# A change to a kernel

A Trainium2 kernel in raw Bass. Each change is traced through the code before it is run; then its result is given, and at the end why.

## The inputs

From the reference program:

~~~python
D_MODEL = 1024
BATCH = 1
SEQ = 512
DEPTH = 2
GRID_W = 64
CTX_LEN = 256
ATTN_HEADS = 4
ATTN_HEAD_DIM = 64
ATTN_V_DIM = 2 * ATTN_HEAD_DIM
ATTN_WIDTH = ATTN_HEADS * ATTN_V_DIM
QK_WIDTH = ATTN_HEADS * 2 * ATTN_HEAD_DIM
POOL_WINDOWS = (2, 4, 8, 16)
POOL_WIDTH = D_MODEL // 4
POOL_GROUP = POOL_WIDTH // len(POOL_WINDOWS)
CONV_WIDTH = D_MODEL // 4
CONV_KERNEL = 31
CONV_PAD = CONV_KERNEL // 2
MIX_WIDTH = ATTN_WIDTH + POOL_WIDTH + CONV_WIDTH
IN_WIDTH = 2 * QK_WIDTH + ATTN_WIDTH + POOL_WIDTH + 2 * CONV_WIDTH
SPLITS = (QK_WIDTH, 2 * QK_WIDTH, 2 * QK_WIDTH + ATTN_WIDTH,
          2 * QK_WIDTH + ATTN_WIDTH + POOL_WIDTH,
          2 * QK_WIDTH + ATTN_WIDTH + POOL_WIDTH + CONV_WIDTH)
FFN_HIDDEN = ((8 * D_MODEL + 3 * 256 - 1) // (3 * 256)) * 256
ROPE_THETA = 10000.0
EPS = 1e-6
BLOCK_Q = 128
DEPTH_2 = 1
V_HEAD_DIM = 128
QK_NOPE_DIM = 128
QK_ROPE_DIM = 64
Q_LORA_RANK = 256
KV_LORA_RANK = 256
MLA_HEADS = D_MODEL // (2 * V_HEAD_DIM)
def setup_inputs(seed=0):
    out = dict(first_inputs(seed))
    for name, value in second_inputs(seed + 1).items():
        if name != "x":
            out[name + "_2"] = value
    return out
def setup_inputs(seed=0):
    import zlib
    import numpy as np
    out = dict(_drawn_inputs(seed))
    spreads = {}
    factors = {'b_mod': 3.061,
     'norm1_g': 8.0,
     'q_norm_g': 8.0,
     'k_norm_g': 8.0,
     'lambda_q1': 6.71,
     'lambda_k1': 8.0,
     'lambda_q2': 27.064,
     'lambda_k2': 2.846,
     'subln_g': 46.277,
     'pool_scale': 8.0,
     'conv_dw_b': 64.0,
     'conv_ln_g': 64.0,
     'conv_ln_b': 64.0,
     'norm2_g': 6.446,
     'ctx_2': 6.376,
     'c_ctx_2': 2.701,
     'b_mod_2': 2.929,
     'g_norm_mix_2': 4.187,
     'g_norm_ffn_2': 16.298,
     'g_q_norm_2': 24.841,
     'w_uq_2': 3.503,
     'g_kv_norm_2': 24.499,
     'lb_fwd_2': 8.0,
     'lb_bwd_2': 8.0,
     'g_hgrn_norm_2': 44.445}
    for name, (base, spread) in spreads.items():
        noise = np.random.default_rng([zlib.crc32(name.encode()), seed]).standard_normal(out[name].shape)
        drawn = base * np.exp(spread * noise) if base else spread * noise
        out[name] = __import__('jax').numpy.asarray(drawn.astype(out[name].dtype))
    for name, factor in factors.items():
        out[name] = (out[name] * factor).astype(out[name].dtype)
    return out
~~~

## The kernel

This version passes the check below. Parts that the changes do not touch are left out, as marked.

~~~python
import math
from contextlib import ExitStack
import numpy as np
import concourse.bass as bass
from concourse import mybir
F32 = mybir.dt.float32
F32R = mybir.dt.float32r
I32 = mybir.dt.int32
ALU = mybir.AluOpType
ACT = mybir.ActivationFunctionType
AXX = mybir.AxisListType.X
P = 128
D = 1024
KD = D // P
LAT, CTX = 512, 256
TOK = LAT + CTX
# ... lines 17 to 22 left out
PAD = TAPS // 2
# ... lines 24 to 26 left out
POOL_LAT, POOL_CTX = WPAD, 3 * WPAD + LAT
CONV_W = PAD + LAT + PAD + CTX + PAD
CONV_LAT, CONV_CTX = PAD, 2 * PAD + LAT
HID = 2816
GROUPS = (6, 6, 6, 4)
MODN = 6 * D // 256
# ... lines 33 to 40 left out
C_ID, C_ONE, C_BLK, C_SWA, C_SWB, C_MF, C_MB, C_INVI, C_INVE, C_EPS, C_N = (
# ... lines 42 to 78 left out
def program(nc, a, out, layers=3):
    n_in = (10, 10, 14)
    base_in, base_out, base_ffn = [], [], []
# ... lines 82 to 89 left out
    parts = [[(0, LAT), (LAT, CTX)] if t == TOK else [(0, LAT)] for t in tok_all]
    units = []
    for l in range(3):
# ... lines 93 to 97 left out
        units.append(us)
    unit_base = [0, len(units[0]), len(units[0]) + len(units[1])]
    comps = (2, 2, 1)
# ... lines 101 to 120 stand in the diff
    w_out = [a["w_out"][0], a["w_out"][1], a["w_out_2"][0]]
    w_gate = [a["w_ffn_in"][0][:, 0:HID], a["w_ffn_in"][1][:, 0:HID], a["w_gate_2"][0]]
    w_up = [a["w_ffn_in"][0][:, HID:2 * HID], a["w_ffn_in"][1][:, HID:2 * HID], a["w_up_2"][0]]
# ... lines 124 to 138 left out
    def in_width(l, b):
        return sum(w for _, w in in_pieces(l, b))
    ctx = ExitStack()
    with ctx:
        def sb(name, shape, dt=F32, scope=ctx):
            return scope.enter_context(nc.sbuf_tensor(name, shape, dt))
        def sem(name):
            return ctx.enter_context(nc.semaphore(name))
        const = sb("const", [P, C_N])
        rot = sb("rot", [P, 2, TOK])
        col_a = sb("col_a", [P, A_ROWS])
        col_b = sb("col_b", [P, P])
        col_c = sb("col_c", [64, 8])
        cond = sb("cond", [P, 2, KD, 2])
        lam = sb("lam", [P, 2])
        lam_exp = sb("lam_exp", [P, 4])
        lam_prod = sb("lam_prod", [64, 4])
# ... lines 156 to 163 stand in the diff
        w_hi = sb("w_hi", [P, 2, 2048], F32R)
        w_lo = sb("w_lo", [P, 2, 2048], F32R)
        pool_wt = sb("pool_wt", [P, 2, P])
        mod_w = sb("mod_w", [P, 2, 2048])
# ... lines 168 to 177 left out
        h_hi = sb("h_hi", [P, KD, TOK], F32R)
# ... lines 179 to 194 left out
        h_lo = sb("h_lo", [P, KD, TOK], F32R)
# ... lines 196 to 210 left out
            v_nat = sb("v_nat", [P, TOK // P, 512], F32, s)
# ... lines 212 to 233 left out
        v_l = v_h
# ... lines 235 to 244 left out
        ps = ctx.enter_context(nc.psum_tensor("ps", [P, 4096], F32))
        ident = const[:, C_ID:C_ID + P]
        ones = const[:, C_ONE:C_ONE + P]
        eps = const[:, C_EPS:C_EPS + 1]
        const_in, vec_in, x_in_done, rot_in = sem("const_in"), sem("vec_in"), sem("x_in_done"), sem("rot_in")
        vec_t, cols_ready, cond_ready = sem("vec_t"), sem("cols_ready"), sem("cond_ready")
        lam_mul, lam_sum, lam_e = sem("lam_mul"), sem("lam_sum"), sem("lam_e")
# ... lines 252 to 258 stand in the diff
        n_sq, n_ss, n_std, n_xg, n_hi, n_h = (sem("n_sq"), sem("n_ss"), sem("n_std"), sem("n_xg"), sem("n_hi"),
                                              sem("n_h"))
        conv_sg = sem("conv_sg")
        p_sq, p_qg, p_ps, p_std, p_done = sem("p_sq"), sem("p_qg"), sem("p_ps"), sem("p_std"), sem("p_done")
        at_s, at_max, at_exp, at_a = sem("at_s"), sem("at_max"), sem("at_exp"), sem("at_a")
        at_t, at_copied, at_pv, at_saved = sem("at_t"), sem("at_copied"), sem("at_pv"), sem("at_saved")
        pad_ready, pool_ready = sem("pad_ready"), sem("pool_ready")
        m_sq, m_ss, m_std, m_o, m_hi, m_lo = (sem("m_sq"), sem("m_ss"), sem("m_std"), sem("m_o"), sem("m_hi"),
                                              sem("m_lo"))
# ... lines 268 to 280 left out
        uq_in, g_silu, m_f, ctx2_landed = sem("uq_in"), sem("g_silu"), sem("m_f"), sem("ctx2_landed")
        act_step, dve_step, pool_step = sem("act_step"), sem("dve_step"), sem("pool_step")
        o_t, o_copied, stored = sem("o_t"), sem("o_copied"), sem("stored")
        block = ctx.enter_context(nc.Block())
        def ffn_blocks(l):
            b, g0 = base_ffn[l], 0
            for g in GROUPS:
# ... lines 288 to 293 stand in the diff
        q_scale = 1.0 / math.sqrt(192)
        @block.sync
        def _(sp):
            sp.dma_start(const[:, :], a["const"]).then_inc(const_in, 16)
# ... lines 298 to 309 left out
            for name, r in (("q_norm_g", B_QG), ("k_norm_g", B_KG)):
                for half in range(2):
                    sp.dma_start(vec_b[r:r + 2, 64 * half:64 * half + 64], a[name]).then_inc(vec_in, 16)
            for i, name in enumerate(("lambda_q1", "lambda_k1", "lambda_q2", "lambda_k2")):
                sp.dma_start(vec_c[2 * i:2 * i + 2, :], a[name]).then_inc(vec_in, 16)
            sp.dma_start(x_in[:, 0:4, :], a["x"][0].rearrange("(t p) d -> p t d", p=P)).then_inc(x_in_done, 16)
            sp.dma_start(x_in[:, 4:6, :], a["ctx"][0].rearrange("(t p) d -> p t d", p=P)).then_inc(x_in_done, 16)
            def load_mod(m):
# ... lines 318 to 324 stand in the diff
                sp.dma_start(mod_bias[0:1, i % 2, :], b_mod[l][cols].rearrange("(o n) -> o n", o=1)
                             ).then_inc(mod_landed[i % 2], 16)
            def load_in(l, b):
                n = base_in[l] + b
                s = n % 2
                if n >= 2:
                    sp.wait_ge(lo_ready, n - 1)
                w = in_width(l, b)
                to = raw[:, s, 0:KD * w].rearrange("p (k n) -> p k n", n=w)
                pieces = in_pieces(l, b)
                at = 0
                for first, width in pieces:
                    src = w_in[l][:, first:first + width].rearrange("(k p) n -> p k n", p=P)
                    if len(pieces) == 2:
                        sp.dma_start(to[:, :, at:at + width], src).then_inc(w_landed[s], 16)
                    else:
                        sp.dma_start(to[:, 0:4, :], src[:, 0:4, :]).then_inc(w_landed[s], 16)
                        sp.dma_start(to[:, 4:8, :], src[:, 4:8, :]).then_inc(w_landed[s], 16)
                    at += width
            def load_cols(n, s, weights, cols, k):
                sp.wait_ge(lo_ready, n - 1)
                to = raw[:, s, 0:k * 256].rearrange("p (k n) -> p k n", n=256)
# ... lines 347 to 352 stand in the diff
            for l in range(layers):
# ... lines 354 to 361 stand in the diff
                    else:
                        sp.wait_ge(pw_ps, 2 * l)
                    for g in range(4):
                        half = 64 * (g % 2)
# ... lines 366 to 372 stand in the diff
                    for k in range(2):
                        src = a["w_uq_2"][0][k * P:(k + 1) * P, :].rearrange("p (h n) -> p h n", h=HEADS)
                        sp.dma_start(w_uq[:, k, 0:512].rearrange("p (h n) -> p h n", h=HEADS), src[:, :, 0:P]).then_inc(uq_in, 16)
                        sp.dma_start(w_uq[:, k, 512:768].rearrange("p (h n) -> p h n", h=HEADS), src[:, :, P:192]
                                     ).then_inc(uq_in, 16)
                        sp.dma_start(w_ukv[:, k, :], a["w_ukv_2"][0][k * P:(k + 1) * P, :]).then_inc(uq_in, 16)
# ... lines 379 to 384 stand in the diff
                            sp.wait_ge(lo_ready, i * 2 + (b_up + s - 1))
                            to = raw[:, s, :].rearrange("p (k n) -> p k n", n=256)
                            cols = bass.ds(i * 256 + (g0 + s) * P, P)
                            for half, weights in ((0, w_gate[l]), (128, w_up[l])):
# ... lines 389 to 394 stand in the diff
                                      bass.ds(i * 512 + 256 * s, 256), g)
            for t in range(4):
                sp.wait_ge(o_copied, 2 * t + 2)
                sp.dma_start(out[0, t * P:(t + 1) * P, :], y_out[:, t, :]).then_inc(stored, 16)
            sp.wait_ge(stored, 64)
# ... lines 400 to 406 stand in the diff
                if u >= 1:
                    pe.wait_ge(at_copied, unit_base[l] + u)
                for k in range(us[u]["nk"] // P):
                    ins = pe.transpose(ps[:, 2048 + P * k:2048 + P * k + P], probs[:, u % 2, 0, P * k:P * k + P], ident)
                ins.then_inc(at_t, 1)
            def times_v(u):
                if not us[u]["last"]:
                    return
                j, nk = pv_number(l, u), us[u]["nk"] // P
                pe.wait_ge(at_copied, unit_base[l] + u + 1)
                if j > pv_base[l]:
                    pe.wait_ge(at_saved, j)
                gw = us[u]["gw"]
                for k in range(nk):
                    ins = pe.matmul(ps[:, 3072:3072 + gw], values(us[u]["k0"] // P + k, us[u]["h"]), probs_t[:, k, 0:gw],
                                    start=(k == 0), stop=(k == nk - 1))
                ins.then_inc(at_pv, 1)
            for u, v in enumerate(us):
                for c in range(nc_):
                    if u >= 1:
                        pe.wait_ge(at_exp, comp_base[l] + nc_ * (u - 1) + c + 1)
                    pieces = [(0, 256)] if v["nk"] == CTX else [(0, 512), (512, 256)]
                    terms = scores(v, c)
                    for k0, kw in pieces:
                        for j, (q, keys) in enumerate(terms):
# ... lines 432 to 446 stand in the diff
        def attention_act(act, l, output):
            us, nc_ = units[l], comps[l]
# ... lines 449 to 470 left out
                    save(u - 2)
# ... lines 472 to 478 stand in the diff
                e0, sm = probs[:, u % 2, 0, 0:nk], small[:, u % 2, :]
                dve.wait_ge(at_exp, comp_base[l] + nc_ * (u + 1))
                link(dve.reciprocal(sm[:, 4:4 + nc_], sm[:, 2:2 + nc_]))
                if nc_ == 2:
                    e1 = probs[:, u % 2, 1, 0:nk]
                    link(dve.tensor_scalar(e1, e1, sm[:, 5:6], lam[:, l:l + 1], ALU.mult, ALU.mult))
                    ins = dve.scalar_tensor_tensor(e0, e0, sm[:, 4:5], e1, ALU.mult, ALU.subtract)
                else:
                    ins = dve.tensor_scalar(e0, e0, sm[:, 4:5], None, ALU.mult)
                ins.then_inc(at_a, 1)
            done = 0
            for u, v in enumerate(us):
                for c in range(nc_):
# ... lines 492 to 500 stand in the diff
                        background(j)
# ... lines 502 to 509 stand in the diff
        def block_floats(n):
            for l in range(3):
                if n < base_out[l]:
# ... lines 513 to 523 left out
        def spans(width):
            return [(0, LAT), (LAT, CTX)] if width == TOK else [(0, LAT)]
        ORDER = [list(range(NCH_LAT, NCH)) + list(range(NCH_LAT)),
                 list(range(NCH - 1, NCH_LAT - 1, -1)) + list(range(NCH_LAT - 1, -1, -1))]
        STATE = [5, 6, 7, 0, 1, 2, 3, 4, 5, 6, 7]
        def state_at(c):
            return 1024 * (c % 2) + P * (c // 2)
        def last_layer_pe(pe, products, products_nat, block_ready):
# ... lines 532 to 610 left out
            for h in range(HEADS):
# ... lines 612 to 615 left out
                for k in range(2):
                    for t0, tw in spans(TOK):
                        at = 1024 * h + t0
# ... lines 619 to 621 left out
            for t in range(TOK // P):
                pe.wait_ge(l_taken, 7 + t)
                for k in range(2):
                    cols = w_ukv[:, k, :].rearrange("p (h n) -> p h n", n=256)[:, :, P:256]
# ... lines 626 to 628 left out
            pe.wait_ge(l_taken, 16)
            def scores(u, c):
# ... lines 631 to 637 stand in the diff
                    pe.wait_ge(m_std, 8 + h - 1)
                pe.matmul(ps[:, 1024 * (h % 2):1024 * (h % 2) + LAT], ones, mix_sq[:, h % 2, :], start=True, stop=True
                          ).then_inc(m_ss, 1)
        def last_layer_act(act, next_hi, split_hi):
            act.wait_ge(lb_diff, 1)
            act.activation(lb[:, :, 0, :], lb[:, :, 1, :], ACT.Sigmoid).then_inc(lb_ready, 1)
            for b in range(14):
                n = base_in[2] + b
                next_hi(n)
                at = 2048 * (n % 2)
# ... lines 648 to 723 left out
        def last_layer_dve(dve, link):
# ... lines 725 to 749 left out
            for h in range(HEADS):
                for d in range(2):
# ... lines 752 to 781 left out
                    for j, c in enumerate(ORDER[d][:-1]):
# ... lines 783 to 786 left out
                        else:
                            frm = g_state[:, P * STATE[j - 1]:P * STATE[j - 1] + P]
# ... lines 789 to 804 left out
            dve.tensor_tensor(kpe[:, :], kpe[:, :], l_tmp[:, 0:TOK], ALU.add).then_inc(l_norm, 1)
            for j in range(2):
                dve.wait_ge(l_up, 7 + j)
                dve.wait_ge(l_norm, 4)
                link(dve.tensor_tensor(l_tmp[:, 0:LAT], ps[:, 2048 + 1024 * j:2048 + 1024 * j + LAT], rot[:, 1, 0:LAT], ALU.mult))
                link(dve.tensor_tensor(q_rope[:, j, :], q_rope[:, j, :], rot[:, 0, 0:LAT], ALU.mult))
# ... lines 811 to 817 stand in the diff
                                  ).then_inc(m_lo, 1)
            for h in range(HEADS):
                dve.wait_ge(m_std, 8 + h + 1)
                link(dve.reciprocal(mix_root[:, h % 2, :], mix_root[:, h % 2, :]))
                dve.scalar_tensor_tensor(hq[:, h, :], hq[:, h, :], col_a[:, A_GHN:A_GHN + 1], mix_root[:, h % 2, :],
                                         ALU.mult, ALU.mult).then_inc(m_o, 1)
# ... lines 824 to 833 left out
        def _(pool):
# ... lines 835 to 838 left out
            steps = [0]
            def link(ins):
# ... lines 841 to 846 stand in the diff
                    split_lo(base_in[l] + b, b, block_floats(base_in[l] + b))
                if l < 2:
                    if l == 0:
                        pool.wait_ge(xt_done, XT_STEPS)
                    else:
                        pool.wait_ge(gemm_done, base_in[l])
# ... lines 853 to 865 left out
                if l < 2:
# ... lines 867 to 870 left out
                    def add(to, frm, t, lo, hi, shift_a, shift_b):
# ... lines 872 to 895 left out
        def _(act):
# ... lines 897 to 930 left out
            for l in range(layers):
# ... lines 932 to 946 left out
                else:
                    for b in range(10):
                        n = base_in[l] + b
# ... lines 950 to 955 stand in the diff
                                                     ACT.Copy)
                            ins.then_inc(psum_free[n % 2], 1)
                        if b >= 8:
                            act.activation(conv_acc[:, b - 8, 0:T], ps[:, bank + 1024:bank + 1024 + T], ACT.Sigmoid
                                           ).then_inc(conv_sg, 1)
# ... lines 961 to 1048 left out
        def _(dve):
            steps = [0]
            def link(ins):
                steps[0] += 1
                ins.then_inc(dve_step, 1)
                dve.wait_ge(dve_step, steps[0])
            def mod_step(m, before):
# ... lines 1056 to 1062 stand in the diff
                                    ps[:, 3840:3844].rearrange("p (e c) -> p e c", c=2)).then_inc(mod_saved, 1)
                if m:
                    dve.tensor_copy(mod_row[:, mod_at[m] % 2, :], ps[0:2, 3584:3840]).then_inc(mod_copied, 1)
            def mod_list(ms):
                for m, before in zip(ms + [None], [None] + ms):
                    mod_step(m, before)
            def norm(ni, gain, mods_needed):
                T = norm_tokens(ni)
                l, which = ni // 2, ni % 2
                if ni < 6:
                    dve.wait_ge(mod_saved, mods_needed)
                    link(dve.scalar_tensor_tensor(gscale[:, :, :], modc[:, l % 2, 24 * which + 8:24 * which + 16, :], 1.0,
                                                  col_a[:, gain:gain + KD].unsqueeze(2).to_broadcast([P, KD, 2]),
                                                  ALU.add, ALU.mult))
                dve.wait_ge(n_std, ni + 1)
                link(dve.reciprocal(rstd[:, 0:T], rstd[:, 0:T]))
                def low(m):
                    dve.wait_ge(n_hi, KD * ni + m + 1)
                    for c, (t0, tw) in enumerate(spans(T)):
# ... lines 1082 to 1096 left out
                    if m >= 1:
                        low(m - 1)
# ... lines 1099 to 1104 stand in the diff
                    for c, (t0, tw) in enumerate(sp_):
                        xt = x[:, bass.ds(pair * 4 + (2 * s + t), 1), t0:t0 + tw].squeeze(1)
                        gate = modc_flat[:, bass.ds(pair * 8 + (96 * (l % 2) + 2 * (chunk + 2 * s + t) + c), 1)]
                        at = 2048 * s + 1024 * t + t0
                        ins = dve.scalar_tensor_tensor(xt, ps[:, at:at + tw], gate, xt, ALU.mult, ALU.add)
                ins.then_inc(psum_free[s], 1)
# ... lines 1111 to 1128 left out
            dve.wait_ge(lam_e, 1)
            for l in range(2):
# ... lines 1131 to 1136 stand in the diff
                    for s in range(4):
                        tt, half = s // 2, s % 2
# ... lines 1139 to 1141 left out
                                        ).then_inc(x_ready, 1)
                norm(2 * l, (A_N1, A_N1 + 8, A_GM)[l], (8, 48, 72)[l])
# ... lines 1144 to 1153 stand in the diff
                        elif b < 8:
                            dve.wait_ge(pad_ready, 2 * l + 2)
                            for t0, tw in parts[l]:
                                at = POOL_CTX if t0 else POOL_LAT
# ... lines 1158 to 1164 stand in the diff
                                                        conv_acc[:, b - 8, t0:t0 + tw], ALU.mult)
                        ins.then_inc(psum_free[n % 2], 1)
# ... lines 1167 to 1193 left out
                    width = CONV_W - 2 * PAD if l == 0 else LAT
                    def conv_tap(j):
                        k, t = j // 2, j % 2
                        w = col_b[:, 62 * l + 2 * k + t:62 * l + 2 * k + t + 1]
                        frm, acc = u_conv[:, t, k:k + width], conv_acc[:, t, 0:width]
# ... lines 1199 to 1201 left out
                        else:
                            dve.wait_ge(c_acc, 2 * TAPS * l + j - 1)
                            ins = dve.scalar_tensor_tensor(acc, frm, w, acc, ALU.mult, ALU.add)
# ... lines 1205 to 1211 stand in the diff
                            for t0, tw in parts[l]:
                                at = POOL_CTX if t0 else POOL_LAT
# ... lines 1214 to 1245 left out
                        ins.then_inc(c_yn, 1)
                    for t in range(2):
# ... lines 1248 to 1262 stand in the diff
                            tile = bass.ds(i * 2 + s, 1)
# ... lines 1264 to 1271 left out
        def _(pe):
            def mod_step(m, before):
                if before:
                    pe.wait_ge(mod_copied, mod_at[before] + 1)
                    for e in range(2):
                        ins = pe.matmul(ps[:, 3840 + 2 * e:3842 + 2 * e], mod_row[:, mod_at[before] % 2, P * e:P * e + P],
                                        ident[0:2, 0:2], start=True, stop=True)
                    if not m:
                        ins.then_inc(mod_cols, 1)
                if m:
                    l, j = m
                    i = mod_at[m]
                    if i and not before:
                        pe.wait_ge(mod_saved, i)
                    pe.wait_ge(mod_landed[i % 2], 32 * (i // 2 + 1))
                    for k in range(KD):
                        pe.matmul(ps[0:2, 3584:3840], cond[:, l // 2, k, :], mod_w[:, i % 2, 256 * k:256 * k + 256],
                                  start=(k == 0), stop=False)
                    pe.matmul(ps[0:2, 3584:3840], ones[0:1, 0:2], mod_bias[0:1, i % 2, :], start=False, stop=True
                              ).then_inc(mod_sum, 1)
# ... lines 1292 to 1294 left out
            def norm(ni, next_block):
                pe.wait_ge(psum_free[0], next_block // 2) if next_block else None
                T = norm_tokens(ni)
                for m in range(KD):
                    pe.wait_ge(n_sq, KD * ni + m + 1)
# ... lines 1300 to 1308 stand in the diff
                    m = cols.stop - cols.start
                    for k in range(k_tiles):
                        if t == 0 and k_ready:
                            k_ready(k)
                        for j, (w, v) in enumerate(((wh, hi), (wh, lo), (wl, hi))):
                            for t0, tw in sp_:
# ... lines 1315 to 1322 stand in the diff
                    for k in range(KD):
# ... lines 1324 to 1329 stand in the diff
                if used is not None:
                    pe.wait_ge(psum_free[s], used)
# ... lines 1332 to 1349 left out
            for l in range(layers):
# ... lines 1351 to 1364 left out
                else:
                    for b in range(10):
                        n = base_in[l] + b
# ... lines 1368 to 1376 stand in the diff
                        w = T if i < 4 else TOK
# ... lines 1378 to 1388 left out
                    pe.wait_ge(p_done, 8 * l + 8)
# ... lines 1390 to 1396 stand in the diff
                        return ins
                    for h in range(HEADS):
# ... lines 1399 to 1401 left out
                        over(ones, lambda t0, tw: qk[:, 4 + h % 2, t0:t0 + tw], 1024 * (h % 2)).then_inc(m_ss, 1)
# ... lines 1403 to 1416 left out
                    pe.wait_ge(m_lo, 8 * l + 5)
                    for t in range(2):
                        pe.wait_ge(c_sq, 2 * l + t + 1)
                        ins = over(ones, lambda t0, tw: qk[:, 4 + t, t0:t0 + tw], 2048, t == 0, t == 1)
# ... lines 1421 to 1440 stand in the diff
                            block_ready(n, s, i + b_down // 2)
                            products(s, g, 256, parts[l], hid_hi, hid_lo,
                                     (lambda k: pe.wait_ge(f_lo, f_base(l, g0) + k + 1)) if s == 0 else None)
# ... lines 1444 to 1448 left out
            for t in range(8):
                if t >= 2:
                    pe.wait_ge(o_copied, t - 1)
                for k in range(4):
                    at = 1024 + 512 * (t % 2) + P * k
# ... lines 1454 to 1476 left out
~~~

## The check

Each version is built for the chip and then run in the instruction-level simulator with its race detector on. The run must end, and the outputs must be finite and agree with the reference within bounds. A version can fail by a data race, a semaphore race, a deadlock, NaN or inf, wrong values, a read of memory that it has not written, or a refusal by the build. The simulator fills memory that was never written with NaN and refuses most reads of bytes that still belong to an earlier tile.

## Change 1, to the kernel above

~~~diff
--- before.py
+++ after.py
@@ -101,20 +101,29 @@
     comp_base = [0, 2 * unit_base[1], 2 * unit_base[2]]
     pv_base = [0, 8, 12]
     mods_first = [(0, j) for j in range(8)]
-    mods_in = [[(0, j) for j in range(8, MODN)] + [(1, j) for j in range(MODN)], [(2, j) for j in range(MODN)], []]
-    if layers == 1:
-        mods_in[0] = mods_in[0][:16]
-    if layers == 2:
-        mods_in[1] = []
-    mod_at = {}
-    for m in mods_first + mods_in[0] + mods_in[1]:
-        mod_at[m] = len(mod_at)
-    mod_lists = [ms[-1] for ms in [mods_first] + mods_in if ms]
-    def unit_mods(l, u):
-        steps = list(zip(mods_in[l] + [None], [None] + mods_in[l])) if mods_in[l] else []
-        k = len(units[l])
-        mine = steps[u * len(steps) // k:(u + 1) * len(steps) // k]
-        return mine[:1], mine[1:]
+    mods_with = {}
+    todo = [(0, j) for j in range(8, MODN)]
+    for b, k in ((1, 2), (2, 2), (3, 2), (4, 2), (5, 2), (6, 1), (7, 1), (8, 2), (9, 2)):
+        mods_with[base_in[0] + b], todo = todo[:k], todo[k:]
+    if layers > 1:
+        for b in range(4):
+            mods_with[base_out[0] + b] = [(1, 2 * b), (1, 2 * b + 1)]
+    todo = [(2, j) for j in range(8)] if layers > 2 else []
+    for b, k in ((1, 1), (2, 2), (3, 2), (4, 2), (5, 1)):
+        mods_with[base_in[1] + b], todo = todo[:k], todo[k:]
+    straight = [(n, m) for n, ms in sorted(mods_with.items()) for m in ms]
+    mod_order = mods_first + [m for n, m in straight if n < base_ffn[0]]
+    mod_order += [(1, j) for j in range(8, MODN)] if layers > 1 else []
+    mod_order += [m for n, m in straight if n >= base_ffn[0]]
+    mod_order += [(2, j) for j in range(8, MODN)] if layers > 2 else []
+    mod_at = {m: i for i, m in enumerate(mod_order)}
+    def mod_both(m):
+        return m[0] == 0 or m[1] < 8
+    mod_block = {m: n for n, m in straight}
+    mod_ops = [0]
+    for m in mod_order:
+        mod_ops.append(mod_ops[-1] + (0 if m in mods_first else 2 * KD if mod_both(m) else KD))
+    FFN_MODS = {0: 8, GROUPS[0]: 8 + GROUPS[0], HID // P - GROUPS[3]: MODN - GROUPS[3]}
     w_mod = [a["w_mod"][0], a["w_mod"][1], a["w_mod_2"][0]]
     b_mod = [a["b_mod"][0], a["b_mod"][1], a["b_mod_2"][0]]
     w_in = [a["w_in"][0], a["w_in"][1], a["w_in_2"][0]]
@@ -156,8 +165,9 @@
         gsub = sb("gsub", [P, 2])
         modc = sb("modc", [P, 2, 48, 2])
         gscale = sb("gscale", [P, KD, 2])
-        mod_row = sb("mod_row", [2, 2, 256])
-        mod_bias = sb("mod_bias", [1, 2, 256])
+        mod_bias = sb("mod_bias", [P, 2, 256])
+        mod_ctx = sb("mod_ctx", [P, 2, 256])
+        mod_row = mod_ctx[0:2, :, :]
         small = sb("small", [P, 2, 8])
         x = sb("x", [P, KD, TOK])
         raw = sb("raw", [P, 2, 2048])
@@ -252,7 +262,7 @@
         xt_done, x_ready = sem("xt_done"), sem("x_ready")
         mod_landed = [sem("mod_landed0"), sem("mod_landed1")]
         mod_sum, mod_copied, mod_cols = sem("mod_sum"), sem("mod_copied"), sem("mod_cols")
-        mod_saved, gs_ready = sem("mod_saved"), sem("gs_ready")
+        mod_saved, mod_mul, bias_clear = sem("mod_saved"), sem("mod_mul"), sem("bias_clear")
         w_landed = [sem("w_landed0"), sem("w_landed1")]
         hi_ready, lo_ready, gemm_done = sem("hi_ready"), sem("lo_ready"), sem("gemm_done")
         psum_free = [sem("psum_free0"), sem("psum_free1")]
@@ -288,6 +298,20 @@
                 yield b, b + g, g0, g
                 b += g + 4
                 g0 += g
+        def ffn_mods(l, g0):
+            return l + 1 < layers and g0 in FFN_MODS
+        def mod_part(ring, part, both):
+            if part and both:
+                return mod_ctx[:, ring, :]
+            return mod_w[:, ring, 1024 * part:1024 * part + 256]
+        MOD_AT = 1792
+        def mod_save(copy, n):
+            ms = mods_with.get(n, [])
+            if ms:
+                l, j = ms[0]
+                at = 2048 * (n % 2) + MOD_AT
+                copy(modc[:, l % 2, 2 * j:2 * (j + len(ms)), :],
+                     ps[:, at:at + 4 * len(ms)].rearrange("p (e c) -> p e c", c=2)).then_inc(mod_saved, len(ms))
         def f_base(l, g0):
             return l * (HID // P) + g0
         ED = 2 * HEADS
@@ -318,7 +342,13 @@
                 l, j = m
                 i = mod_at[m]
                 if i >= 2:
-                    sp.wait_ge(mod_sum, i - 1)
+                    before = mod_order[i - 2]
+                    if before in mods_first:
+                        sp.wait_ge(mod_sum, i - 1)
+                    elif before in mod_block:
+                        sp.wait_ge(gemm_done, mod_block[before] + 1)
+                    else:
+                        sp.wait_ge(gemm_done, base_in[before[0]])
                 cols = slice(256 * j, 256 * j + 256)
                 sp.dma_start(mod_w[:, i % 2, :].rearrange("p (k n) -> p k n", n=256),
                              w_mod[l][:, cols].rearrange("(k p) n -> p k n", p=P)).then_inc(mod_landed[i % 2], 16)
@@ -347,6 +377,7 @@
                 src = weights[:, cols].rearrange("(k p) n -> p k n", p=P)
                 sp.dma_start(to[:, 0:k // 2, :], src[:, 0:k // 2, :]).then_inc(w_landed[s], 16)
                 sp.dma_start(to[:, k // 2:k, :], src[:, k // 2:k, :]).then_inc(w_landed[s], 16)
+            sp.wait_ge(bias_clear, 1)
             for m in mods_first:
                 load_mod(m)
             sp.dma_start(rot[:, :, :], a["rot_a"]).then_inc(rot_in, 16)
@@ -354,8 +385,11 @@
                 if l == 2:
                     sp.wait_ge(gemm_done, base_in[2])
                     sp.dma_start(ctx2_in[:, :, :], a["ctx_2"][0].rearrange("(t p) d -> p t d", p=P)).then_inc(ctx2_landed, 16)
-                for b in range(n_in[l]):
-                    load_in(l, b)
+                for b in range(n_in[l] + 1):
+                    if b < n_in[l]:
+                        load_in(l, b)
+                    for m in mods_with.get(base_in[l] + b - 1, []):
+                        load_mod(m)
                 if l < 2:
                     if l == 0:
                         sp.wait_ge(pad_ready, 1)
@@ -366,7 +400,7 @@
                         sp.dma_start(pool_wt[half:half + 64, g // 2, half:half + 64], a["pool_w"][l][g]).then_inc(pw_in, 16)
                 for b in range(2):
                     load_cols(base_out[l] + b, b, w_out[l], slice(256 * b, 256 * b + 256), KD)
-                for m in mods_in[l]:
+                for m in mods_with.get(base_out[l], []):
                     load_mod(m)
                 if l == 2:
                     sp.wait_ge(g_o, ED)
@@ -379,6 +413,11 @@
                     sp.dma_start(rot[:, :, :], a["rot_b"]).then_inc(rot_in, 16)
                 for b in range(2, 4):
                     load_cols(base_out[l] + b, b % 2, w_out[l], slice(256 * b, 256 * b + 256), KD)
+                for b in range(1, 4):
+                    for m in mods_with.get(base_out[l] + b, []):
+                        load_mod(m)
+                if base_out[l] + 3 in mods_with:
+                    sp.wait_ge(gemm_done, base_ffn[l])
                 for b_up, b_down, g0, g in ffn_blocks(l):
                     with sp.Fori(0, g // 2) as i:
                         for s in range(2):
@@ -389,6 +428,15 @@
                                 sp.dma_start(to[:, :, half:half + 128],
                                              weights[:, cols].rearrange("(k p) n -> p k n", p=P)
                                              ).then_inc(w_landed[s], 16)
+                            if ffn_mods(l, g0):
+                                j = FFN_MODS[g0]
+                                sp.wait_ge(gemm_done, i * 2 + (b_up + s - 1))
+                                cols = bass.ds(i * 512 + 256 * (j + s), 256)
+                                sp.dma_start(mod_w[:, s, :].rearrange("p (k n) -> p k n", n=256),
+                                             w_mod[l + 1][:, cols].rearrange("(k p) n -> p k n", p=P)
+                                             ).then_inc(mod_landed[s], 16)
+                                sp.dma_start(mod_bias[0:1, s, :], b_mod[l + 1][cols].rearrange("(o n) -> o n", o=1)
+                                             ).then_inc(mod_landed[s], 16)
                     with sp.Fori(0, 2) as i:
                         for s in range(2):
                             load_cols(i * 2 + (b_down + s), s, w_down[l][g0 * P:(g0 + g) * P, :],
@@ -400,7 +448,7 @@
         mix_f = v_nat[:, 0:3, :].rearrange("p a b -> p (a b)").rearrange("p (s t) -> p s t", t=TOK)
         def pv_number(l, u):
             return pv_base[l] + sum(v["last"] for v in units[l][:u])
-        def attention_pe(pe, l, scores, values, mod_step):
+        def attention_pe(pe, l, scores, values):
             us, nc_ = units[l], comps[l]
             def turn(u):
                 pe.wait_ge(at_a, unit_base[l] + u + 1)
@@ -432,15 +480,10 @@
                             ins = pe.matmul(ps[:, 1024 * c + k0:1024 * c + k0 + kw], q, keys(v["k0"] + k0, kw),
                                             start=(j == 0), stop=(j == len(terms) - 1))
                     ins.then_inc(at_s, 1)
-                early, late = unit_mods(l, u)
-                for m, before in early:
-                    mod_step(m, before)
                 if u >= 2:
                     times_v(u - 2)
                 if u >= 1:
                     turn(u - 1)
-                for m, before in late:
-                    mod_step(m, before)
             times_v(len(us) - 2)
             turn(len(us) - 1)
             times_v(len(us) - 1)
@@ -472,7 +515,7 @@
             save(len(us) - 2)
             copy_turned(len(us) - 1)
             save(len(us) - 1)
-        def attention_dve(dve, l, link, mod_step, background):
+        def attention_dve(dve, l, link, background):
             us, nc_ = units[l], comps[l]
             def combine(u):
                 nk = us[u]["nk"]
@@ -492,9 +535,6 @@
                     dve.wait_ge(at_s, comp_base[l] + nc_ * u + c + 1)
                     dve.tensor_reduce(small[:, u % 2, c:c + 1], ps[:, 1024 * c:1024 * c + v["nk"]], AXX, ALU.max, negate=True
                                       ).then_inc(at_max, 1)
-                early, late = unit_mods(l, u)
-                for m, before in early:
-                    mod_step(m, before)
                 if background:
                     upto = (u + 1) * 2 * TAPS // len(us)
                     for j in range(done, upto):
@@ -502,8 +542,6 @@
                     done = upto
                 if u >= 1:
                     combine(u - 1)
-                for m, before in late:
-                    mod_step(m, before)
             combine(len(us) - 1)
         vec_dmas = 14 + 3 + 2 + 1 + 4 + 4
         XT_STEPS = 12
@@ -631,7 +669,7 @@
                 half = slice(64 * (u["h"] % 2), 64 * (u["h"] % 2) + 64)
                 return [(q_nope[:, u["h"], u["q"]:u["q"] + P], lambda k0, kw: k_nope[:, u["h"], k0:k0 + kw]),
                         (q_rope[half, u["h"] // 2, u["q"]:u["q"] + P], lambda k0, kw: kpe[half, k0:k0 + kw])]
-            attention_pe(pe, 2, scores, lambda kt, h: v_l[:, kt, h * P:h * P + P], None)
+            attention_pe(pe, 2, scores, lambda kt, h: v_l[:, kt, h * P:h * P + P])
             for h in range(HEADS):
                 pe.wait_ge(m_sq, 8 + h + 1)
                 if h >= 2:
@@ -811,7 +849,7 @@
                 ins = dve.tensor_tensor(q_rope[:, j, :], q_rope[:, j, :], l_tmp[:, 0:LAT], ALU.add)
                 ins.then_inc(l_turned, 1)
                 dve.wait_ge(l_turned, j + 1)
-            attention_dve(dve, 2, link, None, None)
+            attention_dve(dve, 2, link, None)
             for h in range(HEADS):
                 dve.wait_ge(m_hi, 16 + h + 1)
                 dve.tensor_tensor(h_lo[:, h, 0:LAT], o_mla[:, h, :], h_hi[:, h, 0:LAT].bitcast(F32), ALU.subtract
@@ -841,6 +879,7 @@
                 steps[0] += 1
                 ins.then_inc(pool_step, 1)
                 pool.wait_ge(pool_step, steps[0])
+            pool.memset(mod_bias[:, :, :], 0.0).then_inc(bias_clear, 1)
             pool.memset(pool_wt[:, :, :], 0.0).then_inc(pad_ready, 1)
             for l in range(layers):
                 for b in range(2):
@@ -950,6 +989,7 @@
                         next_hi(n)
                         bank = 2048 * (n % 2)
                         if b < 4:
+                            mod_save(lambda to, frm: act.activation(to, frm, ACT.Copy), n)
                             w = T if b < 2 else TOK
                             for t in range(2):
                                 ins = act.activation(qk[:, 2 * b + t, 0:w], ps[:, bank + 1024 * t:bank + 1024 * t + w],
@@ -1056,7 +1096,7 @@
                 if m:
                     dve.wait_ge(mod_sum, mod_at[m] + 1)
                 else:
-                    dve.wait_ge(mod_cols, mod_lists.index(before) + 1)
+                    dve.wait_ge(mod_cols, 1)
                 if before:
                     l, j = before
                     dve.tensor_copy(modc[:, l % 2, 2 * j:2 * j + 2, :],
@@ -1099,6 +1139,30 @@
                 if ni < 6:
                     low(KD - 1)
             modc_flat = modc[:, :, :, :].rearrange("p a b c -> p (a b c)")
+            modc_lat = modc[:, :, :, 0:1].rearrange("p a b c -> p (a b) c")
+            def mod_multiply(layer, both, ring, landed, base):
+                dve.wait_ge(mod_landed[ring], landed)
+                for step in range(2 * KD if both else KD):
+                    part = 1 - step % 2 if both else step % 2
+                    tile = step // 2 if both else KD // 2 * part + step // 2
+                    c = part if both else 0
+                    w, to = mod_w[:, ring, 256 * tile:256 * tile + 256], mod_part(ring, part, both)
+                    by = cond[:, layer // 2, tile, c:c + 1]
+                    if step >= 2:
+                        dve.wait_ge(mod_mul, base + (step - 1))
+                    elif step == 1 and both:
+                        dve.wait_ge(mod_mul, base + 1)
+                    if step >= 2:
+                        ins = dve.scalar_tensor_tensor(to, w, by, to, ALU.mult, ALU.add)
+                    elif both or step == 0:
+                        ins = dve.scalar_tensor_tensor(to, w, by, mod_bias[:, ring, :], ALU.mult, ALU.add)
+                    else:
+                        ins = dve.tensor_scalar(to, w, by, None, ALU.mult)
+                    ins.then_inc(mod_mul, 1)
+            def mods_multiply(n):
+                for m in mods_with.get(n, []):
+                    i = mod_at[m]
+                    mod_multiply(m[0], mod_both(m), i % 2, 32 * (i // 2 + 1), mod_ops[i])
             def add_to_x(pair, n0, s, l, chunk, sp_):
                 dve.wait_ge(gemm_done, pair * 2 + (n0 + 1))
                 for t in range(2):
@@ -1131,6 +1195,7 @@
                 link(dve.scalar_tensor_tensor(lam[:, l:l + 1], lam_exp[:, l:l + 1], LAMBDA_INIT[l],
                                               lam_exp[:, 2 + l:3 + l], ALU.add, ALU.subtract))
             mod_list(mods_first)
+            dve.wait_ge(cond_ready, 4)
             for l in range(layers):
                 T = tok_all[l]
                 if l == 2:
@@ -1144,10 +1209,16 @@
                 if l == 2:
                     last_layer_dve(dve, link)
                 else:
-                    for b in range(4, 10):
+                    for b in range(10):
                         n = base_in[l] + b
                         bank = 2048 * (n % 2)
+                        mods_multiply(n)
+                        if b < 4:
+                            continue
                         dve.wait_ge(gemm_done, n + 1)
+                        if b >= 8:
+                            dve.wait_ge(conv_sg, 2 * l + b - 7)
+                        mod_save(dve.tensor_copy, n)
                         if b < 6:
                             ins = dve.tensor_copy(v_nat[:, :, 256 * (b - 4):256 * (b - 3)],
                                                   ps[:, bank:bank + 1536].rearrange("p (t n) -> p t n", n=256))
@@ -1158,7 +1229,6 @@
                                 ins = dve.tensor_copy(u_pool[:, b - 6, at:at + tw], ps[:, bank + t0:bank + t0 + tw])
                         else:
                             dve.wait_ge(pad_ready, 2 * l + 3)
-                            dve.wait_ge(conv_sg, 2 * l + b - 7)
                             for t0, tw in parts[l]:
                                 at = CONV_CTX if t0 else CONV_LAT
                                 ins = dve.tensor_tensor(u_conv[:, b - 8, at:at + tw], ps[:, bank + t0:bank + t0 + tw],
@@ -1205,7 +1275,8 @@
                         ins.then_inc(c_acc, 1)
                     for s in range(2):
                         dve.wait_ge(psum_free[s], base_out[l] // 2)
-                    attention_dve(dve, l, link, mod_step, conv_tap)
+                    attention_dve(dve, l, link, conv_tap)
+                    mods_multiply(base_out[l])
                     dve.wait_ge(pool_ready, l + 1)
                     for t in range(2):
                         for win, rows in ((win_s, slice(0, 64)), (win_t, slice(64, 128))):
@@ -1248,15 +1319,27 @@
                         dve.wait_ge(m_hi, 8 * l + 7 + t)
                         dve.tensor_tensor(h_lo[:, 6 + t, 0:T], mix_f[:, t, 0:T], h_hi[:, 6 + t, 0:T].bitcast(F32),
                                           ALU.subtract).then_inc(m_lo, 1)
-                with dve.Fori(0, 2) as i:
-                    for s in range(2):
-                        add_to_x(i, base_out[l] + s, s, l, 16, parts[l])
+                for b in range(4):
+                    if b >= 1:
+                        mods_multiply(base_out[l] + b)
+                    dve.wait_ge(gemm_done, base_out[l] + b + 1)
+                    mod_save(dve.tensor_copy, base_out[l] + b)
+                    add_to_x(b // 2, base_out[l] + b % 2, b % 2, l, 16, parts[l])
                 norm(2 * l + 1, (A_N2, A_N2 + 8, A_GF)[l], (24, 48, 72)[l])
                 for b_up, b_down, g0, g in ffn_blocks(l):
                     with dve.Fori(0, g // 2) as i:
                         for s in range(2):
                             f = i * 2 + (f_base(l, g0) + s)
+                            if ffn_mods(l, g0):
+                                j = FFN_MODS[g0]
+                                m = mod_at[l + 1, j]
+                                mod_multiply(l + 1, False, s, i * 32 + 32 * (m // 2 + 1),
+                                             i * (2 * KD) + (mod_ops[m] + s * KD))
                             dve.wait_ge(f_silu, f + 1)
+                            if ffn_mods(l, g0):
+                                dve.tensor_copy(modc_lat[:, bass.ds(i * 4 + (48 * ((l + 1) % 2) + 2 * (j + s)), 2), :],
+                                                ps[:, 2048 * s + MOD_AT:2048 * s + MOD_AT + 2].unsqueeze(2)
+                                                ).then_inc(mod_saved, 1)
                             dve.tensor_tensor(ffn_h[:, s, 0:T], ffn_sg[:, s, 0:T], ps[:, 2048 * s + 1024:2048 * s + 1024 + T],
                                               ALU.mult).then_inc(psum_free[s], 1)
                             dve.wait_ge(f_hi, f + 1)
@@ -1300,9 +1383,27 @@
                     for t0, tw in spans(T):
                         ins = pe.matmul(ps[:, t0:t0 + tw], ones, sq[:, m % 2, t0:t0 + tw], start=(m == 0), stop=(m == KD - 1))
                     ins.then_inc(n_ss, 1)
+            def mod_part_sum(s, k, ring, both):
+                at = 2048 * s + MOD_AT + 4 * k
+                for e in range(2):
+                    for part in range(2):
+                        to = at + 2 * e + part if both else at + e
+                        ins = pe.matmul(ps[:, to:to + 1], mod_part(ring, part, both)[:, P * e:P * e + P], ones[:, 0:1],
+                                        start=(both or part == 0), stop=(both or part == 1))
+                return ins
+            def mods_sum(n):
+                ms = mods_with.get(n, [])
+                if not ms:
+                    return None
+                def run():
+                    for k, m in enumerate(ms):
+                        pe.wait_ge(mod_mul, mod_ops[mod_at[m] + 1])
+                        ins = mod_part_sum(n % 2, k, mod_at[m] % 2, mod_both(m))
+                    return ins
+                return run
             def views(s, k, w):
                 return [t[:, s, 0:k * w].rearrange("p (k n) -> p k n", n=w) for t in (w_hi, w_lo)]
-            def products(s, k_tiles, width, sp_, hi, lo, k_ready=None):
+            def products(s, k_tiles, width, sp_, hi, lo, k_ready=None, then=None):
                 wh, wl = views(s, k_tiles, width)
                 for t in range((width + P - 1) // P):
                     cols = slice(t * P, min(width, t * P + P))
@@ -1315,8 +1416,10 @@
                                 at = 2048 * s + 1024 * t + t0
                                 ins = pe.matmul(ps[0:m, at:at + tw], w[:, k, cols], v[:, k, t0:t0 + tw],
                                                 start=(k == 0 and j == 0), stop=(k == k_tiles - 1 and j == 2))
+                if then:
+                    ins = then()
                 ins.then_inc(gemm_done, 1)
-            def products_nat(s, width, tiles):
+            def products_nat(s, width, tiles, then=None):
                 wh, wl = views(s, KD, width)
                 for t in range(tiles):
                     rows = slice(t * P, t * P + P)
@@ -1324,6 +1427,8 @@
                         for j, (w, v) in enumerate(((wh, h_hi), (wh, h_lo), (wl, h_hi))):
                             ins = pe.matmul(ps[:, 2048 * s + width * t:2048 * s + width * (t + 1)], v[:, k, rows],
                                             w[:, k, :], start=(k == 0 and j == 0), stop=(k == KD - 1 and j == 2))
+                if then:
+                    ins = then()
                 ins.then_inc(gemm_done, 1)
             def block_ready(n, s, used):
                 pe.wait_ge(lo_ready, n + 1)
@@ -1368,9 +1473,10 @@
                         block_ready(n, n % 2, n // 2 if n >= 2 else None)
                         kr = (lambda k: pe.wait_ge(n_h, KD * 2 * l + k + 1)) if b == 0 else None
                         if 4 <= b < 6:
-                            products_nat(n % 2, 256, TOK // P)
+                            products_nat(n % 2, 256, TOK // P, mods_sum(n))
                         else:
-                            products(n % 2, KD, in_width(l, b), spans(TOK if b in (2, 3) else T), h_hi, h_lo, kr)
+                            products(n % 2, KD, in_width(l, b), spans(TOK if b in (2, 3) else T), h_hi, h_lo, kr,
+                                     mods_sum(n))
                     for s in range(2):
                         pe.wait_ge(psum_free[s], base_out[l] // 2)
                     for i in range(8):
@@ -1390,7 +1496,7 @@
                     def scores(u, c):
                         return [(qk[64 * c:64 * c + 64, u["h"], u["q"]:u["q"] + P],
                                  lambda k0, kw: qk[64 * c:64 * c + 64, 4 + u["h"], k0:k0 + kw])]
-                    attention_pe(pe, l, scores, lambda kt, h: v_nat[:, kt, h * P:h * P + P], mod_step)
+                    attention_pe(pe, l, scores, lambda kt, h: v_nat[:, kt, h * P:h * P + P])
                     def over(lhs, src, at, first=True, last=True):
                         for t0, tw in parts[l]:
                             ins = pe.matmul(ps[:, at + t0:at + t0 + tw], lhs, src(t0, tw), start=first, stop=last)
@@ -1421,20 +1527,26 @@
                     ins.then_inc(c_ss, 1)
                     pe.wait_ge(m_lo, 8 * l + 6)
                     pe.wait_ge(c_yc, 2 * l + 2)
-                with pe.Fori(0, 2) as i:
-                    for s in range(2):
-                        n = i * 2 + (base_out[l] + s)
-                        block_ready(n, s, i + base_out[l] // 2)
-                        products(s, KD, 256, parts[l], h_hi, h_lo,
-                                 (lambda k: pe.wait_ge(m_lo, 8 * l + k + 1)) if s == 0 else None)
+                for b in range(4):
+                    n = base_out[l] + b
+                    block_ready(n, n % 2, n // 2)
+                    products(n % 2, KD, 256, parts[l], h_hi, h_lo,
+                             (lambda k: pe.wait_ge(m_lo, 8 * l + k + 1)) if b == 0 else None, mods_sum(n))
                 norm(2 * l + 1, base_ffn[l])
                 for b_up, b_down, g0, g in ffn_blocks(l):
+                    def mods_at(i, s):
+                        def run():
+                            m = mod_at[l + 1, FFN_MODS[g0]]
+                            pe.wait_ge(mod_mul, i * (2 * KD) + (mod_ops[m] + (s + 1) * KD))
+                            return mod_part_sum(s, 0, s, False)
+                        return run
                     with pe.Fori(0, g // 2) as i:
                         for s in range(2):
                             n = i * 2 + (b_up + s)
                             block_ready(n, s, i + b_up // 2)
                             products(s, KD, 256, parts[l], h_hi, h_lo,
-                                     (lambda k: pe.wait_ge(n_h, KD * (2 * l + 1) + k + 1)) if s == 0 else None)
+                                     (lambda k: pe.wait_ge(n_h, KD * (2 * l + 1) + k + 1)) if s == 0 else None,
+                                     mods_at(i, s) if ffn_mods(l, g0) else None)
                     with pe.Fori(0, 2) as i:
                         for s in range(2):
                             n = i * 2 + (b_down + s)
~~~

### Trace

1. The hunks, in order.
   - Tables: `mods_with`, `mod_order`, `mod_at`, `mod_ops`, `mod_both` and `FFN_MODS` replace the per-unit lists.
   - SBUF: `mod_bias` grows to 128 partitions, `mod_ctx` is new, and `mod_row` becomes its rows 0:2.
   - Semaphores: `mod_mul` and `bias_clear` arrive; `gs_ready` goes.
   - Helpers: `mod_part`, and `mod_save` reading `ps` at column 1792 of a slot.
   - SP: new waits in `load_mod`, loads moved beside the blocks, loads inside the FFN `Fori`.
   - Attention: the mod steps leave PE and DVE.
   - Pool: a memset of `mod_bias`.
   - ACT: saves for b < 4.
   - DVE: `mod_multiply`, saves, the `conv_sg` wait moved up, the out loop unrolled.
   - PE: `mod_part_sum`, a `then` argument on both product routines, the out loop unrolled.

2. Do the tables cover every mod once? Layer 0 takes j = 8..23 in blocks 1..9: 2+2+2+2+2+1+1+2+2 = 16. Layer 1 takes j = 0..7 in the four out blocks. FFN groups g0 = 0, 6, 18 start at j = 8, 14, 20 with 6, 6, 4 mods, 16 in all. Layer 2 takes 1+2+2+2+1 = 8, then 16. The order runs 0..7, 8..31, 32..47, 48..55, 56..71, so `(1, 8)` and `(2, 8)` have even indices 32 and 56, and ring `s` agrees with index parity in the `Fori`.

3. Is a ring overwritten too early? Index 8 follows 6, and `sp.wait_ge(mod_sum, 7)` covers its matmuls. Index 10 follows 8 in block 1, and gets `gemm_done` >= 2, which the last sum of block 1 raises. Index 32 follows 30 in the last out block, covered by `sp.wait_ge(gemm_done, base_ffn[l])`. A middle FFN trip for block n waits for n-1 completed blocks, so block n-2, the last user of ring s, is done. Index 48 waits for `base_in[1]`. Since `mod_multiply` starts with the `mod_landed` wait, `mod_ctx` reuse is ordered behind the same PE reads.

4. Landed and multiply counts. Index m+2i+s needs `32 * (m // 2 + 1) + 32i`, as written. Two FFN DMAs give 32. The `mod_mul` base is `mod_ops[m] + s*8 + 16i`, and PE waits for the same plus 8. Both sides agree for first and last trips.

5. Does the in-place accumulation lose weights? With `both`, step 0 reads tile 0 into `mod_ctx`; step 1 waits for base+1 before overwriting tile 0; step 2 waits for base+1 and step 3 for base+2, each the previous write of its own accumulator. Without `both`, tiles 0 and 4 become accumulators and each is read before or while it is written. The RAW waits are present; the Trainium skill's VectorE page says that the DRAIN does not make a read-after-write safe even on one engine.

6. Is the bias counted once? Row 0 receives the DMA, and rows 1..127 are zero from `pool.memset(mod_bias[:, :, :], 0.0)`. SP waits for `bias_clear`, and the landed DMA carries that order to DVE. The multiplication by `ones[:, 0:1]` sums partitions and adds the bias once. `mod_row` is finished when DVE passes `dve.wait_ge(mod_cols, 1)`.

7. PSUM. A 768-wide product ends at 1024+768 = 1792; the natural product ends at 1536. The sums use 1792..1799, in the slot's last bank. Their `start` clears that bank's bits, as the Trainium skill's PSUM page states, but every product group there has already ended. In the non-`both` form, e = 0 finishes its pair before e = 1 starts. The accumulation holds.

8. Could two engines read that bank together? For b = 8, 9 ACT reads 1024..1791 for the sigmoid, and DVE's `conv_sg` wait now precedes `mod_save`. For b < 4 only ACT drains; the existing ACT read of the same bank needs the completed block too, and the line that waits is left out. In the FFN the copy follows `f_silu`, and `psum_free` comes after it. Closed by those orders.

9. Saved counts: 8+16 = 24, 32 after the out blocks, 48 after FFN 0, 56 and then 72. ACT's saves precede its `psum_free` increments, PE waits on those, and DVE waits on later `gemm_done`, so the gates are ordered at `add_to_x`. The `norm` thresholds of 24, 48 and 72 can be met.

10. Deadlock on SP? Mods for block b are loaded after input block b+1, and their waits name earlier blocks only. The extra `base_ffn` wait needs just out weights and mods already issued. Nothing circular. The unrolled `block_ready(n, n % 2, n // 2)` gives the old values since `base_out` is even in every layer (10, 62, 118). Space: `mod_row` already reserved 2 KiB per partition, as did `mod_bias`; the total is unchanged.

11. Who now writes each byte of `modc` [P, 2, 48, 2]? Layer 0 and `(1, j < 8)` write both conditions. `(1, j >= 8)` goes through `modc_lat = modc[:, :, :, 0:1]...`, so only condition 0 of `modc[:, 1, 16:48, :]` is written. Before the change, `mod_step` copied both conditions for each mod. Does a reader still take condition 1?

12. `norm(3)`, layer 1, which = 1, is unchanged: `modc[:, l % 2, 24 * which + 8:24 * which + 16, :]` is `modc[:, 1, 32:40, :]`, both conditions. Chunks 32..39 are j = 16..19, FFN mods. No hunk adds a memset of `modc`; earlier writers of condition 1 in slot 1 are only `(1, 0..7)`, chunks 0..15. So 8 values per partition are read that nothing wrote. They hold NaN in the simulator, and the operation takes them for `gscale[:, :, 1]`.

13. Does it reach the output? Layer 1 has 512 tokens there, and `spans(T)` yields c = 0 only, so that column is probably not used further. The read itself still happens on every schedule. Layer 2 uses slot 0, where layer 0 left finite condition 1 values, so its norms read stale but written bytes.

14. Ranking: rings, counts, banks and waits close. The certain fault is the read of unwritten `modc` in `norm(3)`, due after layer 1's out projection. It may be reported as a NaN on the way instead; the cause is unwritten memory. The expectation is a failure there, with some chance that an unused NaN column goes unreported.

Verdict before the run: it reads memory that it has not written, or goes out of bounds (chance of passing: 27 in 100).

### Result

The version read memory that it had not written, or went out of bounds.

~~~text
RuntimeError: Attempt to read data for sbuf tensor modc (id: 16) accessed memory that's partially uninitialized
~~~

## Trying a fix

Step 12 found it: the partially uninitialized `modc` is the full-width read in `norm(3)`, where condition 1 of chunks 32..39 in slot 1 has no writer. A repair must limit `gscale` and `modc` to the `len(spans(T))` conditions that the tokens use, which keeps the latent-only sums.

~~~diff
--- before.py
+++ after.py
@@ -1112,6 +1112,7 @@
                 if ni < 6:
                     dve.wait_ge(mod_saved, mods_needed)
-                    link(dve.scalar_tensor_tensor(gscale[:, :, :], modc[:, l % 2, 24 * which + 8:24 * which + 16, :], 1.0,
-                                                  col_a[:, gain:gain + KD].unsqueeze(2).to_broadcast([P, KD, 2]),
+                    nk = len(spans(T))
+                    link(dve.scalar_tensor_tensor(gscale[:, :, 0:nk], modc[:, l % 2, 24 * which + 8:24 * which + 16, 0:nk], 1.0,
+                                                  col_a[:, gain:gain + KD].unsqueeze(2).to_broadcast([P, KD, nk]),
                                                   ALU.add, ALU.mult))
                 dve.wait_ge(n_std, ni + 1)
~~~

With 512 tokens `spans(T)` has one entry, so `norm(3)` reads only condition 0, which the FFN copies wrote; norms over 768 tokens keep both. No semaphore count or SBUF size changes. The left-out lines of `norm` likely index `gscale` by the same `c`; a whole read there would only meet older values. The remaining risk is a later fault that the early stop hid, in layer 2 or in the values, and it is moderate. Chance of passing: 84 in 100.

The patched version passed the check.

The run confirms that limiting the `gscale` operation ends the refused read and that it hid no second fault that the check can find; no chip run of the patched version is shown. The patch cures the fault and gives up neither the latent-only sums nor an overlap. "A repair must limit" is too strong: an ordered write of finite values to the unwritten half of `modc` would also do. The guess that left-out lines index `gscale` by `c` remains unconfirmed. The body of `norm_tokens` is left out too, so the width of 512 in `norm(3)` is not read from printed code; the pass bears it out, since at 768 tokens the patch would leave that read as it was.

## Why change 1 failed

The rule that unwritten bytes may as a rule not be read is the simulator's. Before the change, `modc[:, l % 2, 2 * j:2 * j + 2, :]` saved both conditions of every mod, so the full-width read in `norm` always had a writer.

On a chip the read would return leftover SBUF bytes into `gscale[:, :, 1]`. Elements are computed independently and `spans(T)` has one entry, so that column is likely unused: checker only. The line that uses `gscale` is left out, and no chip run is shown.

The trace in hindsight. The forecast of the trace was right. Steps 11 and 12 decided it: the save narrowed to condition 0 against an unchanged read of both.

Step 13 is false in "its norms read stale but written bytes": `norm(4)` reads chunks 8..15, mods `(2, 4)` to `(2, 7)`, for which `mod_both` is true, so both conditions are fresh. In the failing version only `norm(5)` of layer 2 would meet stale condition 1 values.

Step 8's order for b < 4 rests on a left-out wait. The doubt in step 14 is settled: the read was reported. The patched version keeps the rings, counts, banks and waits of steps 3 to 10 unchanged, and the check found no fault in them.

To carry over. When a change narrows what a writer stores, such as one condition in place of two, evaluate the slice of every unchanged reader of that buffer for each layer, and check that each element has an earlier writer even where the result is unused.
